# A change to a kernel

A Trainium2 kernel in Tile. Each change is traced through the code before it is run; then its result is given, and at the end why.

## The inputs

From the reference program:

~~~python
D_MODEL = 1024
BATCH = 1
SEQ = 1024
DEPTH = 1
MEM_LEN = 256
N_MIXERS = 4
GROUP_WIDTH = D_MODEL // N_MIXERS
DIL_HEADS = 4
DIL_HEAD_DIM = GROUP_WIDTH // DIL_HEADS
DIL_BRANCHES = ((128, 1), (512, 4), (2048, 16))
ATTN_BLOCK = 128
RET_HEADS = 4
RET_DK = GROUP_WIDTH // RET_HEADS
RET_DV = GROUP_WIDTH // RET_HEADS
RET_CHUNK = 128
GLA_HEADS = 4
GLA_DV = GROUP_WIDTH // GLA_HEADS
GLA_DK = GLA_DV // 2
GLA_GATE_RANK = 16
GLA_TAU = 16.0
GLA_CHUNK = 64
S5_CH = 16
S5_GROUPS = GROUP_WIDTH // S5_CH
S5_STATE = 64
S5_DT_MIN = 1e-3
S5_DT_MAX = 1e-1
MEM_HEADS = 4
MEM_HEAD_DIM = D_MODEL // MEM_HEADS
D_FF = (8 * D_MODEL + 767) // 768 * 256
DEEPNORM_ALPHA = (2 * DEPTH) ** 0.25
DEEPNORM_BETA = (8 * DEPTH) ** -0.25
LN_EPS = 1e-5
NEG_INF = -1e30
D_IN = sum(IN_SIZES)
kernel_name = 'hybrid_dilated_ret_gla_s5_block'
_first_inputs = setup_inputs
_narrow_inputs = setup_inputs
~~~

The reference program's inputs, by name, type and shape:

~~~text
x: float32 [1, 1024, 1024]
mem: float32 [1, 256, 1024]
w_in: float32 [1, 1024, 2832]
ret_gn_g: float32 [1, 256]
gla_w_gate: float32 [1, 16, 128]
gla_b_gate: float32 [1, 128]
gla_gn_g: float32 [1, 256]
s5_a_re: float32 [1, 16, 64]
s5_a_im: float32 [1, 16, 64]
s5_log_dt: float32 [1, 16]
s5_b_re: float32 [1, 16, 64, 16]
s5_b_im: float32 [1, 16, 64, 16]
s5_c_re: float32 [1, 16, 16, 64]
s5_c_im: float32 [1, 16, 16, 64]
s5_d: float32 [1, 16, 16]
s5_w_glu: float32 [1, 256, 256]
s5_b_glu: float32 [1, 256]
w_mix_out: float32 [1, 1024, 1024]
ln_mix_g: float32 [1, 1024]
ln_mix_b: float32 [1, 1024]
w_mem_q: float32 [1, 1024, 1024]
w_mem_kv: float32 [1, 1024, 2048]
w_mem_o: float32 [1, 1024, 1024]
ln_mem_g: float32 [1, 1024]
ln_mem_b: float32 [1, 1024]
w_ff_gate: float32 [1, 1024, 2816]
w_ff_up: float32 [1, 1024, 2816]
w_ff_down: float32 [1, 2816, 1024]
ln_ff_g: float32 [1, 1024]
ln_ff_b: float32 [1, 1024]
~~~

## The kernel

This version passes the check below. Parts that the changes do not touch are left out, as marked.

~~~python
import math
from contextlib import ExitStack
import numpy as np
import concourse.bass as bass
import concourse.tile as tile
from concourse import mybir
F32 = mybir.dt.float32
F32R = mybir.dt.float32r
I32 = mybir.dt.int32
U8 = mybir.dt.uint8
BF16 = mybir.dt.bfloat16
AF = mybir.ActivationFunctionType
ALU = mybir.AluOpType
PSUM = bass.MemoryType.PSUM
P = 128
S = 1024
NT = S // P
D = 1024
KC = D // P
DFF = 2816
NFF = DFF // P
ALPHA = 2.0 ** 0.25
EPS = 1e-5
# ... lines 24 to 33 stand in the diff
        self.tc, self.nc, self.a, self.es = tc, tc.nc, a, ctx
        self.c4 = ctx.enter_context(tc.tile_pool(name="c4", bufs=C4))
        self.cst = ctx.enter_context(tc.tile_pool(name="cst", bufs=1))
        self.sp = ctx.enter_context(tc.tile_pool(name="sp", bufs=4))
        self.wp = ctx.enter_context(tc.tile_pool(name="wp", bufs=1))
        self.psx = ctx.enter_context(ExitStack())
        self.ps = self.psx.enter_context(tc.tile_pool(name="ps", bufs=2, space=PSUM))
        dr = ctx.enter_context(tc.tile_pool(name="ydr", bufs=1, space=bass.MemoryType.DRAM))
        self.ydr = [dr.tile([P, 1024], F32, tag=f"ydr{k}", name=f"ydr{k}") for k in range(9)]
# ... lines 43 to 50 stand in the diff
        self.alt = 0
        self.pe, self.pinned = None, False
        self.wq, self.wi = [], []
        self.t, self.items, self.fi, self.fg = {}, [], 0, None
        z = self.zero = self.half("zero")
        self.nc.gpsimd.memset(z, 0.0)
        self.nc.scalar.activation(out=self.small("warm", [P, 1], bufs=1), in_=z[:, :1], func=AF.Square)
    def pin(self, i):
        if self.pinned and self.pe is not None:
            self.order(i, self.pe)
        self.pe = i
        return i
    def mm(self, *a, **k):
        return self.pin(self.nc.tensor.matmul(*a, **k))
    def tp(self, out, in_):
        return self.pin(self.nc.tensor.transpose(out, in_, self.ident))
    def bank(self, s, n=512):
        return self.ps.tile([P, n], F32, tag="ps", name=self.nm(s))
    def tr(self, s):
        return self.ps.tile([P, 4, P], F32, tag="tr", name=self.nm(s))
    def two(self, s):
        return self.ps.tile([P, 1024], F32, tag="pd", name=self.nm(s))
    def next_w(self, ahead=3):
        while self.wq and len(self.wi) <= ahead:
            self.wi.append(self.loadw(*self.wq.pop(0)))
        return self.wi.pop(0)
    def item(self, name, gen, srcs):
        self.items.append((name, gen, srcs))
# ... lines 79 to 90 left out
    def weave(self, mixer, limit, rate=1.0):
        at = {it[0]: i for i, it in enumerate(self.items)}
# ... lines 93 to 106 left out
    def nm(self, s):
        self.n += 1
        return f"{s}{self.n}"
    def const(self, name, shape, dt=F32, pool=None):
        t = (pool or self.cst).tile(shape, dt, tag=name, name=self.nm(name))
        self.nc.sync.dma_start(t, self.a[name])
        return t
    def big(self, s, dt=F32):
        t = self.c4.tile([P, 1024], dt, tag="c4", name=self.nm(s))
        i = self.nc.gpsimd.memset(t[:, 0:2].bitcast(F32), 0.0)
        if self.touch is not None:
            self.order(i, self.touch)
        self.touch = i
        return t
    def half(self, s, dt=F32):
        return self.sp.tile([P, 512], dt, tag="t2", name=self.nm(s))
    def small(self, s, shape, dt=F32, bufs=4):
        return self.sp.tile(shape, dt, tag=s, name=self.nm(s), bufs=bufs)
    def split(self, hi, lo, src):
        return (self.nc.scalar.copy(out=hi, in_=src),
                self.nc.vector.tensor_tensor(out=lo, in0=src, in1=hi.bitcast(F32), op=ALU.subtract))
    def split_all(self, parts):
        for hi, lo, src in parts:
            self.nc.scalar.copy(out=hi, in_=src)
        for hi, lo, src in parts:
            self.last = self.nc.vector.tensor_tensor(out=lo, in0=src, in1=hi.bitcast(F32), op=ALU.subtract)
    def loadw(self, src, n=1024):
        raw = self.wp.tile([P, WCH], F32, tag="wraw", name=self.nm("wraw"), bufs=3)
        load = self.nc.sync.dma_start(raw[:, :n], src)
        hi = self.wp.tile([P, WCH], F32R, tag="whi", name=self.nm("whi"), bufs=4)
        lo = self.wp.tile([P, WCH], F32R, tag="wlo", name=self.nm("wlo"), bufs=4)
        self.last_load = (load, *self.split(hi[:, :n], lo[:, :n], raw[:, :n]))
# ... lines 139 to 147 left out
    def mm3(self, out, l, r, start, stop, **k):
        mm = self.mm
        mm(out, l[0], r[0], start=start, stop=False, **k)
        mm(out, l[0], r[1], start=False, stop=False, **k)
        mm(out, l[1], r[0], start=False, stop=stop, **k)
# ... lines 153 to 157 left out
    def rsqrt(self, v, n, s):
# ... lines 159 to 164 left out
        if n == 1:
            for last in (False, True):
                ts(out=t, in0=y, scalar1=y, scalar2=v, op0=ALU.mult, op1=ALU.mult)
                if last:
# ... lines 169 to 174 left out
        for last in (False, True):
            nc.vector.tensor_tensor(out=t, in0=y, in1=y, op=ALU.mult)
            nc.vector.tensor_tensor(out=t, in0=t, in1=v, op=ALU.mult)
            if last:
# ... lines 179 to 185 left out
    def bcast_row(self, name):
        t = self.big(name)
        self.gate(self.nc.sync.dma_start(t, self.a[name]), self.last)
        return t
    def residual(self, x, sl, i, ps, scale):
        if i == 0:
            self.acc[id(x)] = self.small("lnacc", [P, 8], bufs=9)
        a = self.acc[id(x)]
        return self.nc.vector.scalar_tensor_tensor(out=x[:, sl], in0=x[:, sl], scalar=scale, in1=ps, op0=ALU.mult,
                                                   op1=ALU.add, accum_out=a[:, i:i + 1])
    def layer_norm(self, x, g, b, n):
        nc = self.nc
        m = self.small("lnm", [P, 1])
        nc.vector.tensor_reduce(out=m, in_=self.acc.pop(id(x))[:, :n], axis=mybir.AxisListType.X, op=ALU.add)
        nc.vector.tensor_scalar(out=m, in0=m, scalar1=-1.0 / D, scalar2=None, op0=ALU.mult)
        sq = self.half("sq").bitcast(BF16)
        v = self.small("lnv", [P, 1])
        nc.scalar.activation(out=sq, in_=x, func=AF.Square, bias=m, scale=1.0, accum_out=v)
        nc.vector.tensor_scalar(out=v, in0=v, scalar1=1.0 / D, scalar2=EPS, op0=ALU.mult, op1=ALU.add)
# ... lines 205 to 216 stand in the diff
                                 accum_out=s[:, i:i + 1])
        nc.vector.tensor_scalar(out=m, in0=a[:, 0:1], scalar1=a[:, 1:2], scalar2=-1.0 / D, op0=ALU.add, op1=ALU.mult)
        nc.vector.tensor_scalar(out=t, in0=m, scalar1=c, scalar2=None, op0=ALU.subtract)
        nc.vector.tensor_scalar(out=t, in0=t, scalar1=t, scalar2=-1.0, op0=ALU.mult, op1=ALU.mult)
        for i in range(2):
            nc.vector.scalar_tensor_tensor(out=x[:, h[i]], in0=x[:, h[i]], scalar=m, in1=g[:, h[i]], op0=ALU.add,
                                           op1=ALU.mult)
        nc.vector.tensor_scalar(out=v, in0=s[:, 0:1], scalar1=s[:, 1:2], scalar2=1.0 / D, op0=ALU.add, op1=ALU.mult)
        nc.vector.tensor_scalar(out=v, in0=v, scalar1=t, scalar2=EPS, op0=ALU.add, op1=ALU.add)
        rs = self.rsqrt(v, 1, "ln")
        if tt < NT - 1:
            nc.scalar.mul(out=x, in_=x, mul=rs)
            nc.gpsimd.tensor_tensor(out=x, in0=x, in1=b, op=ALU.add)
            nc.sync.dma_start(out[tt], x)
        else:
            for i in range(2):
                nc.vector.scalar_tensor_tensor(out=x[:, h[i]], in0=x[:, h[i]], scalar=rs, in1=b[:, h[i]], op0=ALU.mult,
                                               op1=ALU.add)
                nc.sync.dma_start(out[tt][:, h[i]], x[:, h[i]])
# ... lines 236 to 244 left out
    def new_xT(self, s, ks=range(4)):
        return [{k: self.big(s, F32R) for k in ks} for _ in range(2)]
# ... lines 247 to 249 left out
    def mem_load(self):
        m = [[], []]
        for i in range(2):
            raw = self.wp.tile([P, WCH], F32, tag="wraw", name=self.nm("wraw"), bufs=3)
            self.gate(self.nc.sync.dma_start(raw[:, :1024], self.a["memT"][i]), self.last)
            hi, lo = self.big("memh", F32R), self.big("meml", F32R)
            self.split(hi, lo, raw[:, :1024])
            m[0].append(hi)
            m[1].append(lo)
        self.memT = m
    def fill_kv(self):
        m = self.memT
        mem = lambda k: [m[i][k // 4][:, (k % 4) * 256:(k % 4) * 256 + 256] for i in range(2)]
        self.KT = [[self.big("KT", F32R) for _ in range(2)] for _ in range(2)]
        for f in range(8):
            w = self.next_w()
            ps = self.bank("kt", 256)
            for k in range(KC):
                self.mm3(ps, [x[:, k * P:(k + 1) * P] for x in w], mem(k), k == 0, k == KC - 1)
                if k == KC - 1:
                    sl = slice((f % 4) * 256, (f % 4) * 256 + 256)
                    self.split(self.KT[0][f // 4][:, sl], self.KT[1][f // 4][:, sl], ps)
                yield 0.33
        self.V = [[self.big("V", F32R) for _ in range(2)] for _ in range(2)]
        for cg in range(2):
            w = [self.next_w() for _ in range(4)]
            sl = slice(cg * 512, (cg + 1) * 512)
            for mt in range(2):
                ps = self.bank("v")
                for k in range(KC):
                    self.mm3(ps, [x[:, mt * P:(mt + 1) * P] for x in mem(k)],
                             [x[:, (k % 2) * 512:(k % 2) * 512 + 512] for x in w[k // 2]], k == 0, k == KC - 1)
                    if k == KC - 1:
                        self.split(self.V[0][mt][:, sl], self.V[1][mt][:, sl], ps)
                    yield 0.65
    def load_y(self, k):
        raw = self.big("yraw")
        self.gate(self.nc.sync.dma_start(raw, self.ydr[k]), self.late)
        return raw
    def mix_pre(self, hf, anchor):
        raw = [self.big("yraw") for _ in range(2)]
        for k in range(4, 8):
            self.gate(self.nc.sync.dma_start(raw[k // 2 - 2][:, (k % 2) * 512:(k % 2) * 512 + 512],
                                             self.ydr[k][:, hf * 512:(hf + 1) * 512]), anchor)
        self.yT.append(self.new_xT("yT", (2, 3)))
        for k in range(2):
            self.split(self.yT[hf][0][2 + k], self.yT[hf][1][2 + k], raw[k])
    def y_lhs(self, k, tt):
        return [x[:, (tt % 4) * P:(tt % 4 + 1) * P] for x in self.kT(self.yT[tt // 4], k)]
    def mix_part(self, tt, c, w, ks, scale, acc):
        ps = self.bank("mx")
        for k in ks:
            r = [x[:, (k % 2) * 512:(k % 2) * 512 + 512] for x in w[(k - ks[0]) // 2]]
            self.mm3(ps, self.y_lhs(k, tt), r, k == ks[0], k == ks[-1])
            if k == ks[-1]:
                sl = slice(c * 512, (c + 1) * 512)
                if acc:
                    i = self.residual(self.X[tt], sl, c, ps, scale)
                    self.mark = self.mark or i
                else:
                    self.nc.vector.scalar_tensor_tensor(out=self.X[tt][:, sl], in0=self.X[tt][:, sl], scalar=scale,
                                                        in1=ps, op0=ALU.mult, op1=ALU.add)
            yield 0.65
    def fill_mixcd(self):
        self.X = []
        for tt in range(NT):
            self.X.append(self.big("X"))
            self.gate(self.nc.sync.dma_start(self.X[tt], self.a["x"][tt]), self.last)
        for c in range(2):
            w = [self.next_w() for _ in range(2)]
            for tt in range(NT):
                yield from self.mix_part(tt, c, w, range(4, 8), ALPHA, False)
    def fill_mixab(self):
        g, b = self.bcast_row("ln_mix_g"), self.bcast_row("ln_mix_b")
        w = [self.next_w() for _ in range(4)]
        self.x1T = [None, None]
        self.mark = None
        for tt in range(NT):
            if tt % 4 == 0:
# ... lines 329 to 332 left out
                for k in range(4):
                    hi, lo = self.kT(self.yT[hf], k)
                    hi = self.split(hi, lo, yab[k][:, hf * 512:(hf + 1) * 512])[0]
# ... lines 336 to 339 left out
            self.layer_norm(self.X[tt], g, b, 2)
            if tt == 1:
                self.x1T[0] = self.new_xT("x1T")
            if 2 <= tt < 6:
                self.transpose_x(self.X[tt - 2], self.x1T[0], tt - 2)
                yield 0.9
    def fill_q(self, hf, h):
        xT = self.x1T[hf]
        q = self.t[f"q{hf}{h}"] = [self.big("q", F32R) for _ in range(2)]
        ps = self.two("q")
        for f in range(2):
            w = self.next_w()
            for k in range(KC):
                self.mm3(ps[:, f * 512:(f + 1) * 512], [x[:, k * P:(k + 1) * P] for x in w], self.kT(xT, k),
# ... lines 354 to 357 left out
    def mem_scores(self, q, h):
        nc = self.nc
        pp = [self.bank("s").rearrange("p (t m) -> p t m", t=2) for _ in range(2)]
        ps = [pp[t // 2][:, t % 2, :] for t in range(4)]
        for t in range(4):
            for f in range(2):
                ft = 2 * h + f
                self.mm3(ps[t], [x[:, f * 512 + t * P:f * 512 + t * P + P] for x in q],
# ... lines 366 to 368 left out
        for i in range(2):
            nc.vector.tensor_reduce(out=nb[:, 2 * i:2 * i + 2], in_=pp[i], axis=mybir.AxisListType.X, op=ALU.max)
        nc.vector.tensor_scalar(out=nb, in0=nb, scalar1=-1.0 / 16, scalar2=None, op0=ALU.mult)
        pm = self.big("pm").rearrange("p (t m) -> p t m", t=4)
        for t in range(4):
            nc.scalar.activation(out=pm[:, t, :], in_=ps[t], func=AF.Exp,
                                 bias=nb[:, t:t + 1], scale=1.0 / 16, accum_out=l[:, t:t + 1])
# ... lines 376 to 378 left out
    def mem_turn(self, pm):
        pT = [self.big("pT", F32R) for _ in range(2)]
        ps = [self.tr("pt") for _ in range(2)]
# ... lines 382 to 384 left out
        for mt in range(2):
            sl = slice(mt * 512, (mt + 1) * 512)
            self.split(pT[0][:, sl], pT[1][:, sl], ps[mt].rearrange("p a b -> p (a b)"))
        return pT
    def mem_pv(self, pT, h):
        o = [self.big("oT", F32R) for _ in range(2)]
        ps = self.two("pv")
        ps = [ps[:, :512], ps[:, 512:]]
        for dt in range(2):
            for mt in range(2):
                c = h * 256 + dt * P
                self.mm3(ps[dt], [self.V[i][mt][:, c:c + P] for i in range(2)],
# ... lines 397 to 399 left out
    def mem_heads(self, hf):
# ... lines 401 to 411 left out
        o.append(self.mem_pv(pT, 0))
# ... lines 413 to 418 left out
        o.append(self.mem_pv(pT, 1))
# ... lines 420 to 422 left out
        o.append(self.mem_pv(pT, 2))
# ... lines 424 to 427 left out
        w, ps = [self.next_w() for _ in range(4)], self.two("wo")
# ... lines 429 to 434 left out
        o.append(self.mem_pv(pT, 3))
        for i in range(2):
            oT[i].append(o[3][i])
# ... lines 438 to 444 left out
    def xt(self, t):
        if self.xr is None:
            self.transpose_x(self.X[t], self.x1T[t // 4], t)
        else:
            self.x2_turn(t)
    def x2_turn(self, t):
        th, c0 = t // 4, (t % 4) * P
        for kh in range(2):
            if t % 4 == 0:
                self.xr[kh, th] = [self.big("xr") for _ in range(2)]
            ps = self.tr("xt")
            for k in range(4):
                kk = 4 * kh + k
                self.tp(ps[:, k, :], self.X[t][:, kk * P:(kk + 1) * P])
# ... lines 459 to 463 left out
    def x2_version(self, name, src):
        v = self.xv[name] = [[self.big("xv", F32R) for _ in range(2)] for _ in range(2)]
        for kp in range(2):
            self.split(v[0][kp], v[1][kp], src[kp])
    def x2_sums(self):
        tt = lambda e, o, a, b, op: [e.tensor_tensor(out=o[i], in0=a[i], in1=b[i], op=op) for i in range(2)]
        v = self.nc.vector
        b11, b12, b21, b22 = [self.xr[q] for q in ((0, 0), (0, 1), (1, 0), (1, 1))]
        tt(v, b11, b12, b11, ALU.subtract)
        self.x2_version("T1", b11)
        tt(v, b11, b22, b11, ALU.subtract)
        self.x2_version("T2", b11)
        self.qu = [self.big(n) for n in ("gq", "gu2")]
        tt(v, b12, b22, b12, ALU.subtract)
        self.x2_version("B22", b22)
        tt(v, b21, b21, b11, ALU.subtract)
        self.x2_version("T3", b12)
        self.x2_version("T4", b21)
        self.xr = None
    def o_part(self, ps, oT, w, t, ks):
        for k in ks:
            lhs = [oT[i][k // 2][:, (k % 2) * 512 + t * P:(k % 2) * 512 + t * P + P] for i in range(2)]
            r = [x[:, (k % 2) * 512:(k % 2) * 512 + 512] for x in w[k // 2]]
            self.mm3(ps[:, t * 512:(t + 1) * 512], lhs, r, k == 0, k == KC - 1)
    def fill_o(self, hf):
# ... lines 489 to 492 left out
        for c in range(2):
            if c:
                w = [self.next_w() for _ in range(4)]
            for t in range(4) if c else (2, 0, 3):
                tt = 4 * hf + t
                if t == 0 and not c:
                    for i in range(2):
                        self.o_part(pair, oT, w, i, range(6, KC))
                    for i in range(2):
                        self.residual(self.X[tt + i], slice(0, 512), 0, pair[:, i * 512:(i + 1) * 512], ALPHA)
# ... lines 503 to 506 left out
                ps = self.bank("wo")
                for k in range(KC):
                    lhs = [oT[i][k // 2][:, (k % 2) * 512 + t * P:(k % 2) * 512 + t * P + P] for i in range(2)]
                    r = [x[:, (k % 2) * 512:(k % 2) * 512 + 512] for x in w[k // 2]]
                    self.mm3(ps, lhs, r, k == 0, k == KC - 1)
                    if k == KC - 1:
                        self.residual(self.X[tt], slice(c * 512, (c + 1) * 512), c, ps, ALPHA)
                        if c:
                            self.layer_norm(self.X[tt], *self.lnm, 2)
                            self.nc.sync.dma_start(self.xdr[tt], self.X[tt])
# ... lines 517 to 538 left out
    def down_sums(self, i):
        nc = self.nc
        raw = [self.big("dw") for _ in range(2)]
        for r, f in zip(raw, (i, i + NPAIR)):
            nc.sync.dma_start(r, self.a["w_down"][f])
        (b11, b12), (b21, b22) = [(q[:, :512], q[:, 512:]) for q in raw]
        for n, o, x, y in (("T1", b11, b12, b11), ("T3", b12, b22, b12), ("T2", b22, b22, b11), ("T4", b21, b21, b22)):
            nc.gpsimd.tensor_tensor(out=o, in0=x, in1=y, op=ALU.subtract)
            nc.sync.dma_start(self.tdr[i][n], o)
    def versions(self, *raws):
        hi = self.wp.tile([P, WCH], F32R, tag="whi", name=self.nm("whi"), bufs=4)
        lo = self.wp.tile([P, WCH], F32R, tag="wlo", name=self.nm("wlo"), bufs=4)
        for c, raw in zip((0, 512), raws) if len(raws) > 1 else ((0, raws[0]),):
            n = raw.shape[-1]
            self.split(hi[:, c:c + n], lo[:, c:c + n], raw)
        return hi, lo
    def gu_stream(self):
        nc, g = self.nc, self.nc.gpsimd
        wt = lambda: self.wp.tile([P, WCH], F32, tag="wraw", name=self.nm("wraw"), bufs=3)
# ... lines 558 to 560 left out
        def sub(o, x, y, op=ALU.subtract):
            g.tensor_tensor(out=o, in0=x, in1=y, op=op)
        for i in range(NFIRST):
            for q in range(2):
                yield self.versions(load(wt(), i, q))
        for i in range(NPAIR):
            r11 = load(wt(), i, 0)
            if i >= NFIRST:
                yield self.versions(r11)
# ... lines 570 to 572 left out
            s1 = new("gs")
            sub(s1, r21, r22, ALU.add)
            if i >= NFIRST:
                yield self.versions(r12)
            s2 = new("gs")
            sub(s2, s1, r11)
            yield self.versions(s1)
            sub(r21, r11, r21)
            sub(r12, r12, s2)
            yield self.versions(s2)
            yield self.versions(r12)
            yield self.versions(r21)
            yield self.versions(r22)
    def more_v(self, n):
        while len(self.vi) < n:
            v = next(self.vs, None)
            if v is None:
                break
            self.vi.append(v)
    def next_v(self, ahead=2):
        self.more_v(ahead + 1)
        return self.vi.pop(0)
    def gu_prod(self, ps, name, start):
        w, x = self.next_v(), self.xv[name]
        for m in range(2):
            for k in range(4):
                c = m * 512 + k * P
                self.mm3(ps[m], [q[:, c:c + P] for q in w], [q[k // 2][:, (k % 2) * 512:(k % 2) * 512 + 512] for q in x],
                         start and k == 0, k == 3, skip_group_check=True)
            yield m
    def gu_first(self, i, e1=None, mid=None):
        nc, e1 = self.nc, e1 or self.big("ge")
        c, h = [self.bank("gc") for _ in range(2)], self.half("h")
        for m in self.gu_prod(c, "B11", True):
            nc.scalar.copy(out=e1[:, m * 512:m * 512 + 512], in_=c[m])
        if mid:
            mid()
        for m in self.gu_prod(c, "B21", False):
# ... lines 611 to 614 left out
        return e1, h
    def gu_rest(self, i, e1, h):
        nc, v, g = self.nc, self.nc.vector, self.nc.gpsimd
        a, b = [[self.bank(q) for _ in range(2)] for q in ("ga", "gb")]
        q, u = self.qu if i == 0 else [self.big(n) for n in ("gq", "gu2")]
        H = lambda t, m: t[:, m * 512:m * 512 + 512]
        tt = lambda e, o, x, y, op=ALU.add: e.tensor_tensor(out=o, in0=x, in1=y, op=op)
        def finish(t, m, src):
            tt(v, H(t, m), src[m], H(t, m))
            if m == 0:
                nc.scalar.activation(out=H(t, 0), in_=H(t, 0), func=AF.Silu)
            else:
                tt(v, H(t, 0), H(t, 0), H(t, 1), ALU.mult)
        for m in self.gu_prod(b, "T1", True):
            tt(v, H(q, m), b[m], H(e1, m))
        for m in self.gu_prod(a, "T2", True):
            tt(v, H(u, m), a[m], H(e1, m))
        for m in self.gu_prod(b, "B22", False):
            finish(u, m, b)
        for m in self.gu_prod(a, "T3", False):
            finish(q, m, a)
        a11, a21, a22, a12 = h, H(u, 0), H(q, 0), H(e1, 0)
        d = self.hdr[i]
# ... lines 638 to 671 stand in the diff
        self.psx.close()
        self.ps = self.psx.enter_context(self.tc.tile_pool(name="pf", bufs=8, space=PSUM, reuse_waits="tile"))
        self.bank = lambda s: self.ps.tile([P, 512], F32, tag="b", name=self.nm(s))
        self.tr = lambda s: self.bank(s).rearrange("p (a b) -> p a b", a=4)
        e = [self.big("ge") for _ in range(NFIRST)]
        f = [self.gu_first(0, e[0])]
        self.xt(6)
        def mid():
            self.xt(7)
            self.g0 = [self.big(n) for n in ("gr", "gr", "gs", "gs")]
            self.x2_sums()
        f.append(self.gu_first(1, e[1], mid))
        f.append(self.gu_first(2, e[2]))
        for i in range(NPAIR):
# ... lines 686 to 742 stand in the diff
        self.xh[k], self.xl[k] = self.big("xh", F32R), self.big("xl", F32R)
        for hf in range(2):
            sl = slice(hf * 512, (hf + 1) * 512)
            i = (eng.dma_start(raw[:, sl], self.a["xT"][k][:, sl]), nc.scalar.copy(out=self.xh[k][:, sl], in_=raw[:, sl]),
                 nc.vector.tensor_tensor(
                     out=self.xl[k][:, sl], in0=raw[:, sl], in1=self.xh[k][:, sl].bitcast(F32), op=ALU.subtract))
            if k < 2:
                self.chain(i)
                if hf == 0:
                    self.w0.append(self.next_w(0))
                    self.chain(self.last_load)
    def chain(self, ins):
        if self.prev is not None:
            for i, e in zip(ins, self.prev):
                self.order(i, e)
        self.prev = ins
    def xm(self, k, sl):
        return [self.xh[k][:, sl], self.xl[k][:, sl]]
    def proj_first(self):
# ... lines 762 to 764 left out
        acc = [self.two("p0"), self.two("p0"), [self.bank("p0"), self.bank("p0")]]
        acc = [[a[:, :512], a[:, 512:]] for a in acc[:2]] + acc[2:]
        warm = self.tr("warm").rearrange("p a b -> p (a b)")
        for _ in range(4):
# ... lines 769 to 773 left out
        with ExitStack() as es:
# ... lines 775 to 777 left out
            for k in range(KC):
# ... lines 779 to 783 left out
                for f in range(3):
                    for hf in range(2):
                        c = (k % 2 * 384 if k >= 2 else 0) + f * P
                        self.mm3(acc[f][hf], [x[:, c:c + P] for x in w],
                                 self.xm(k, slice(hf * 512, (hf + 1) * 512)), k == 0, k == KC - 1)
            self.s5_setup()
        self.su = []
        for f in range(2):
# ... lines 792 to 795 left out
            self.su.append(t)
            self.nc.sync.dma_start(self.sur[f][:, 3 * P:], t)
        t = self.big("gq")
        for hf in range(2):
            self.last = self.nc.scalar.copy(out=t[:, hf * 512:(hf + 1) * 512], in_=acc[2][hf])
        self.nc.sync.dma_start(self.ydr[8], t)
    def ev_q(self, name):
        t = [None, None]
        self.t[name] = t
        def evac(hf, ps):
            if hf == 0:
                t[:] = [self.big("q", F32R) for _ in range(2)]
            sl, r = slice(hf * 512, (hf + 1) * 512), [slice(0, 64), slice(64, 128)]
            self.split_all([[t[h][r[h], sl], t[h][r[1 - h], sl], ps[r[h]]] for h in range(2)])
        return evac
    def ev_k(self, name):
        res = [None, None, None]
        self.t[name] = res
        def evac(hf, ps):
# ... lines 815 to 817 left out
            sl = slice(hf * 512, (hf + 1) * 512)
            r = [slice(0, 64), slice(64, 128)]
# ... lines 820 to 823 left out
    def ev_fm(self, name, i):
        def evac(hf, ps):
            if hf == 0:
                self.t.setdefault(name, {})[i] = self.big(name)
            self.last = self.copy(self.t[name][i][:, hf * 512:(hf + 1) * 512], ps)
        return evac
    def fill_fm(self, evacs, pre=None):
        if pre:
            pre()
        for evac in evacs:
            w = self.next_w()
            for hf in range(2):
                ps = self.bank("fm")
                for k in range(KC):
                    self.mm3(ps, [x[:, k * P:(k + 1) * P] for x in w], self.xm(k, slice(hf * 512, (hf + 1) * 512)),
# ... lines 839 to 842 left out
    def fill_v(self, name, n):
        c = 4 if n == 256 else 3
        w = [self.next_w() for _ in range(-(-KC // c))]
        out = []
        for tt in range(NT):
            if tt % 4 == 0:
                out.append(self.big(name))
            ps = self.bank(name, n)
            for k in range(KC):
                self.mm3(ps, self.xm(k, slice(tt * P, (tt + 1) * P)),
                         [x[:, (k % c) * n:(k % c + 1) * n] for x in w[k // c]], k == 0, k == KC - 1)
                if k == KC - 1:
                    o = out[tt // 4][:, (tt % 4) * 256:(tt % 4 + 1) * 256]
                    if n > 256:
                        self.last = self.nc.scalar.copy(out=o, in_=ps[:, :256])
                        self.nc.scalar.copy(out=self.glow[:, tt, :], in_=ps[:, 256:])
                    else:
                        self.last = self.centred(o, ps)
                    self.t[name] = [out[q // 4][:, (q % 4) * 256:(q % 4 + 1) * 256] for q in range(tt + 1)]
                yield 0.34
    def centred(self, out, src):
# ... lines 864 to 866 left out
        nc.vector.tensor_reduce(out=m, in_=g(src), axis=mybir.AxisListType.X, op=ALU.add)
        nc.vector.tensor_scalar(out=m, in0=m, scalar1=-1.0 / 64, scalar2=None, op0=ALU.mult)
        return nc.vector.tensor_tensor(out=g(out), in0=g(src), in1=m.unsqueeze(2).to_broadcast([P, 4, 64]), op=ALU.add)
    def dilated(self, f):
        nc = self.nc
        yield from ("dv", f"q{f}", f"k{f}")
        q, k, v = self.t[f"q{f}"], self.t[f"k{f}"], self.t["dv"]
        Z = []
        for h in range(2):
            z = self.big("Z")
            nc.sync.dma_start(z, self.a["dil_bias"][2 * f + h])
            Z.append(z)
        pb, tb = [self.big("dp") for _ in range(2)], [self.big("dpT") for _ in range(3)]
        y = self.big("ya")
        st, l, o, rl = {}, {}, {}, {}
        def scores(j):
# ... lines 883 to 886 left out
            s = st[j] = self.two("ds")
            for c0 in range(0, n, 512):
                c1 = min(n, c0 + 512)
                r, qt = slice(64 * h, 64 * h + 64), slice(i * P, (i + 1) * P)
# ... lines 891 to 894 left out
            nc.vector.tensor_tensor_reduce(out=p[:, :n], in0=s[:, :n], in1=Z[h][:, 1024 - n:],
                                           scale=0.125, scalar=-3e38, op0=ALU.add, op1=ALU.max, accum_out=m)
            nc.vector.tensor_scalar(out=m, in0=m, scalar1=-1.0, scalar2=None, op0=ALU.mult)
            nc.scalar.activation(out=p[:, :n], in_=p[:, :n], func=AF.Exp, bias=m, scale=1.0,
                                 accum_out=l[i][:, h:h + 1])
        def turn(j):
            i = j // 2
            p, pT, t = pb[j % 2], tb[j % 3], st.pop(j)
# ... lines 903 to 908 left out
        def values(i):
            if i % 4 == 0:
                o[i // 4], rl[i // 4] = self.tr("do"), self.half("drl")
# ... lines 912 to 919 left out
        def back(q):
            t, r = self.tr("dy"), self.half("dr")
# ... lines 922 to 940 left out
    def silu_gate(self, g, gn):
        nc = self.nc
        for f in range(2):
            for hf in range(2):
                x = g[f][:, hf * 512:(hf + 1) * 512]
                t = self.half("gate")
                nc.scalar.activation(out=t, in_=x, func=AF.Tanh, scale=0.5)
# ... lines 948 to 950 left out
    def head_turn(self, s):
        x = self.half("oT").rearrange("p (z a n) -> p z a n", z=2, a=2)[:, 0]
        self.nc.scalar.copy(out=x, in_=s[:, :, 256:384])
        return x
    def head_part(self, tt, oT, view, xo):
# ... lines 956 to 963 left out
        sl = slice((tt % 4) * 256, (tt % 4 + 1) * 256)
        last = nc.scalar.copy(out=view(x[:, sl]), in_=src)
        sq = self.hsq[:, sl]
        nc.scalar.activation(out=view(sq), in_=src, func=AF.Square)
        nc.vector.tensor_reduce(out=v[:, (tt % 4) * 4:(tt % 4) * 4 + 4], in_=sq.rearrange("p (g e) -> p g e", e=64),
                                axis=mybir.AxisListType.X, op=ALU.add)
        return last
    def head_norm(self, x, v, scale=None):
# ... lines 972 to 975 left out
        s4 = lambda q: q.unsqueeze(1).to_broadcast([P, 4, 4])
        if scale is not None:
            nc.vector.tensor_tensor(out=g4(v), in0=g4(v), in1=s4(scale[1]), op=ALU.mult)
        nc.vector.tensor_scalar(out=v, in0=v, scalar1=1.0 / 64, scalar2=EPS, op0=ALU.mult, op1=ALU.add)
        rs = self.rsqrt(v, 16, "hn")
        if scale is not None:
            nc.vector.tensor_tensor(out=g4(rs), in0=g4(rs), in1=s4(scale[0]), op=ALU.mult)
        return nc.vector.tensor_tensor(out=x3, in0=x3, in1=b16(rs), op=ALU.mult)
    def head_out(self, x, gate, y, hf):
        sl = slice(hf * 512, (hf + 1) * 512)
# ... lines 986 to 993 left out
    def retention(self):
# ... lines 995 to 998 left out
        self.gate(nc.sync.dma_start(dec[:, :526], self.a["ret_dec"]), self.last)
        kd, g128, sc = dec[:, 512:516], dec[:, 516:518], (dec[:, 518:522], dec[:, 522:526])
        R = self.big("R")
        self.gate(nc.gpsimd.memset(R[:, :128], 0.0), self.last)
        kdt = [self.big("kdt") for _ in range(2)]
# ... lines 1004 to 1014 left out
        for tt in range(NT - 1):
            if tt + 1 < NT - 1:
# ... lines 1017 to 1023 left out
        for tt in range(NT - 1):
            for f in range(2):
                a, b = tt * P + f * 64, (tt + 1) * P + f * 64
                last = nc.vector.scalar_tensor_tensor(out=R[:, b:b + 64], in0=R[:, a:a + 64], scalar=g128[:, f:f + 1],
# ... lines 1028 to 1034 left out
        self.mix_pre(0, last)
        y = [self.big("yb") for _ in range(2)]
        st, xo = {}, {}
        def scores(tt):
            sl = slice(tt * P, (tt + 1) * P)
            s = self.two("rs").rearrange("p (a n) -> p a n", a=2)
            for h in range(4):
                r = slice(64 * (h % 2), 64 * (h % 2) + 64)
                c = (h // 2) * P
                self.mm(s[:, h % 2, c:c + P], k[h // 2][r, sl], q[h // 2][r, sl], start=True, stop=True)
            w = self.half("rw")
            nc.vector.tensor_tensor(out=w.rearrange("p (a n) -> p a n", a=2), in0=s[:, :, :256],
                                    in1=dec[:, :512].rearrange("p (a n) -> p a n", a=2), op=ALU.mult)
            st[tt] = s, w
        def values(tt):
            sl = slice(tt * P, (tt + 1) * P)
            s, w = st.pop(tt)
            for i in range(2 if tt else 1):
                for h in range(4):
                    a, j = h % 2, h // 2
                    r, c = slice(64 * a, 64 * a + 64), (a * 2 + j) * P
# ... lines 1056 to 1061 left out
            st[tt] = self.head_turn(s)
        def back(tt):
            self.late = self.head_part(tt, st.pop(tt), lambda o: o.rearrange("p (j a e) -> p a j e", j=2, a=2), xo)
# ... lines 1065 to 1068 left out
        for tt in range(NT):
            if tt + 1 < NT:
# ... lines 1071 to 1078 left out
        end = back(NT - 1)
# ... lines 1080 to 1084 left out
    def gla(self):
# ... lines 1086 to 1099 left out
        for i in range(2):
            ps = self.two("gz")[:, :512]
            sl = slice(i * 512, (i + 1) * 512)
            self.mm(ps, wg, gT[:16, sl], start=True, stop=True)
            z = self.half("gz")
            nc.scalar.activation(out=z, in_=ps, func=AF.Abs, bias=bg, scale=1.0)
            nc.scalar.activation(out=z, in_=z, func=AF.Exp, scale=-1.0)
            nc.scalar.activation(out=z, in_=z, func=AF.Ln, bias=1.0, scale=1.0)
            nc.vector.tensor_scalar(out=la[:, sl], in0=ps, scalar1=bg, scalar2=0.0, op0=ALU.add, op1=ALU.min)
            anchor = nc.vector.tensor_tensor(out=la[:, sl], in0=la[:, sl], in1=z, op=ALU.subtract)
# ... lines 1110 to 1114 left out
        qi, ke, kd = [self.big("qi") for _ in range(2)], None, la
        nc.scalar.activation(out=eb, in_=b, func=AF.Exp, scale=1.0 / 16)
        for i in range(2):
            self.gate(nc.gpsimd.memset(qi[i], 0.0), anchor)
        for h in range(4):
            r = slice(32 * h, 32 * h + 32)
# ... lines 1121 to 1123 left out
        nc.scalar.activation(out=ke, in_=b, func=AF.Exp, scale=-1.0 / 16)
# ... lines 1125 to 1127 left out
        dcy = self.small("gdcy", [P, 16], bufs=1)
        nc.scalar.activation(out=dcy, in_=b3[:, :, 63], func=AF.Exp, scale=1.0 / 16)
        nc.vector.tensor_tensor(out=la.rearrange("p (c n) -> p c n", n=64), in0=bl.to_broadcast([P, 16, 64]),
                                in1=b3, op=ALU.subtract)
        nc.scalar.activation(out=la, in_=la, func=AF.Exp, scale=1.0 / 16)
# ... lines 1133 to 1144 left out
        R = self.big("gR")
        self.gate(nc.gpsimd.memset(R[:, :64], 0.0), anchor)
        for c in range(15):
            r = slice(64 * (c % 2), 64 * (c % 2) + 64)
# ... lines 1149 to 1161 left out
        y = [self.big("yc") for _ in range(2)]
        att = self.big("gatt")
        self.gate(nc.gpsimd.memset(att, 0.0), anchor)
        st, xo = {}, {}
        def scores(tt):
            sl = slice(tt * P, (tt + 1) * P)
            s = self.two("gs").rearrange("p (a n) -> p a n", a=2)
            for h in range(4):
                r = slice(64 * (h // 2), 64 * (h // 2) + 64)
# ... lines 1171 to 1174 left out
            st[tt] = s, w
        def values(tt):
            s, w = st.pop(tt)
# ... lines 1178 to 1181 left out
            for e in range(2):
                for h in range(4):
                    a, j = h // 2, h % 2
                    r, c = slice(64 * a, 64 * a + 64), (2 * tt + e) * 64
                    self.mm(s[64 * j:64 * j + 64, a, 256 + 64 * e:320 + 64 * e], R[r, c:c + 64], qi[j][r, c:c + 64],
                            start=False, stop=e == 1, tile_position=(64 * a, 64 * j))
            st[tt] = self.head_turn(s)
        def back(tt):
            self.head_part(tt, st.pop(tt), lambda o: o.rearrange("p (a c) -> p a c", a=2), xo)
# ... lines 1191 to 1195 left out
        for tt in range(NT):
            if tt + 1 < NT:
# ... lines 1198 to 1205 left out
        back(NT - 1)
# ... lines 1207 to 1209 left out
    def exp_precise(self, x, n, s):
# ... lines 1211 to 1217 left out
        v.tensor_scalar(out=k, in0=k, scalar1=M, scalar2=None, op0=ALU.subtract)
# ... lines 1219 to 1228 left out
    def sincos(self, ph, m, fh, fl, sn, cs, anchor=None):
# ... lines 1230 to 1233 left out
        v.tensor_scalar(out=sn, in0=ph, scalar1=M, scalar2=M, op0=ALU.add, op1=ALU.subtract)
        v.tensor_tensor(out=ph, in0=ph, in1=sn, op=ALU.subtract)
        v.tensor_tensor(out=sn, in0=fl, in1=m, op=ALU.mult)
        v.tensor_tensor(out=ph, in0=ph, in1=sn, op=ALU.add)
        v.tensor_scalar(out=sn, in0=ph, scalar1=M, scalar2=M, op0=ALU.add, op1=ALU.subtract)
        v.tensor_tensor(out=ph, in0=ph, in1=sn, op=ALU.subtract)
        v.scalar_tensor_tensor(out=cs, in0=ph, scalar=-1.0, in1=ph, op0=ALU.mult, op1=ALU.max)
        self.nc.scalar.activation(out=sn, in_=ph, func=AF.Sin, scale=6.283185)
        self.nc.scalar.activation(out=cs, in_=cs, func=AF.Sin, scale=-6.283185, bias=self.halfpi)
    def s5_setup(self):
        nc = self.nc
        v = nc.vector
        keep = ("fh", "fl", "r8")
        def t(q, *sh):
            if q in keep:
                return self.small("s5" + q, [P] + list(sh), bufs=1)
# ... lines 1250 to 1259 left out
        v.tensor_scalar(out=k, in0=k, scalar1=M, scalar2=None, op0=ALU.subtract)
# ... lines 1261 to 1268 left out
        v.tensor_scalar(out=fh, in0=fh, scalar1=3072.0, scalar2=None, op0=ALU.subtract)
        v.tensor_tensor(out=fl, in0=f, in1=fh, op=ALU.subtract)
# ... lines 1271 to 1297 left out
        v.tensor_tensor(out=fi, in0=fi, in1=x, op=ALU.subtract)
# ... lines 1299 to 1305 left out
        v.tensor_tensor(out=bb[0], in0=bb[0], in1=y, op=ALU.subtract)
# ... lines 1307 to 1314 left out
        for g in range(2):
            r = slice(64 * g, 64 * g + 64)
# ... lines 1317 to 1319 left out
    def s5_powers(self, src, t0, j0, neg, s, eng):
# ... lines 1321 to 1324 left out
        for i in range(2):
# ... lines 1326 to 1334 left out
            for g in range(2):
                r = slice(64 * g, 64 * g + 64)
                o = w4[r, :, :, 16 * g:16 * g + 16]
                if i == 0:
                    v.tensor_tensor(out=o, in0=a4[r], in1=b4[r], op=ALU.subtract)
                elif neg:
                    v.scalar_tensor_tensor(out=o, in0=a4[r], scalar=-1.0, in1=b4[r], op0=ALU.mult, op1=ALU.subtract)
                else:
                    v.tensor_tensor(out=o, in0=a4[r], in1=b4[r], op=ALU.add)
            out.append(w)
        return out
    def s5_tables(self, h):
# ... lines 1347 to 1351 left out
        for i in range(2):
# ... lines 1353 to 1360 left out
            Vw.append(o)
# ... lines 1362 to 1365 left out
        ks = self.half("sKt")
# ... lines 1367 to 1373 left out
        self.s5t.append((Vw, K.rearrange("p (b a c) -> p a b c", a=4, b=2), Cp))
# ... lines 1375 to 1388 left out
    def s5_scan(self, h, Vw, D, rot):
# ... lines 1390 to 1399 left out
        z, zz, s, xs = [self.big("s5z") for _ in range(4)]
        zr, zi, ta, tb = r3(z[:, :512]), r3(z[:, 512:]), r3(zz[:, :512]), r3(zz[:, 512:])
        tt = lambda o, a, b, op: v.tensor_tensor(out=o, in0=a, in1=b, op=op)
# ... lines 1403 to 1413 left out
        tt(zi, zi, tb, ALU.subtract)
# ... lines 1415 to 1419 left out
        lo, hi = slice(0, P - 1), slice(1, P)
        tt(ta, cs, sr, ALU.mult)
        tt(tb, sn, si, ALU.mult)
        tt(xr[:, :, hi], ta[:, :, lo], tb[:, :, lo], ALU.subtract)
# ... lines 1424 to 1436 left out
    def s5_outer(self, h, yp, Cp, X):
# ... lines 1438 to 1440 left out
        tt = lambda o, a, b, op: v.tensor_tensor(out=o, in0=a, in1=b, op=op)
        for tq in range(2):
            for t in range(4):
                for i in range(2):
                    for jj in range(4):
                        self.mm(yp[32 * jj:32 * jj + 32, tq, t, :], C4[i][:, jj, 4 * tq + t, :], X[i][:, jj, :],
                                start=False, stop=i == 1 and t == 3, tile_position=(0, 32 * jj))
        for tq in range(2):
            sl = slice(tq * 512, (tq + 1) * 512)
            yv, u = self.half("s5y"), self.half("s5u")
# ... lines 1451 to 1455 left out
            nc.scalar.activation(out=u, in_=u, func=AF.Tanh, scale=0.7978845608028654)
            v.scalar_tensor_tensor(out=su[:, sl], in0=u, scalar=1.0, in1=yv, op0=ALU.add, op1=ALU.mult)
    def s5_glu(self, D):
        nc, v, g2 = self.nc, self.nc.vector, self.su
        y = D[0:2]
        for f in range(2):
# ... lines 1462 to 1464 left out
            for tq in range(2):
                sl = slice(tq * 512, (tq + 1) * 512)
                for k in range(2):
                    self.mm(ps[:, sl], self.wglu[:, k, f * P:(f + 1) * P], g2[k][:, sl], start=k == 0, stop=k == 1)
            for tq in range(2):
                sl = slice(tq * 512, (tq + 1) * 512)
                th = self.half("s5t")
# ... lines 1472 to 1543 left out
    def items_all(self):
        a = self.a
        dv = [(a["w_dv"][i][:, :min(3, KC - 3 * i) * 272], min(3, KC - 3 * i) * 272) for i in range(3)]
# ... lines 1547 to 1602 left out
def host(i):
# ... lines 1604 to 1624 left out
    for nm in ("ln_mix", "ln_mem", "ln_ff"):
# ... lines 1626 to 1642 left out
    st = lambda q: q.reshape(8, 2, 64, -1).transpose(1, 2, 0, 3).reshape(P, -1)
# ... lines 1644 to 1664 left out
~~~

## The check

Each version is built for the chip and then run in the instruction-level simulator with its race detector on. The run must end, and the outputs must be finite and agree with the reference within bounds. A version can fail by a data race, a semaphore race, a deadlock, NaN or inf, wrong values, a read of memory that it has not written, or a refusal by the build. The simulator fills memory that was never written with NaN and refuses most reads of bytes that still belong to an earlier tile. Tile gives a tile its slot at its first write; tiles of one tag take their slots in the order in which the code first writes them, while other ready work may be reordered; a deadlock over slots is found when the kernel is built.

## Change 1, to the kernel above

~~~diff
--- before.py
+++ after.py
@@ -24,10 +24,8 @@
 WCH = 1024
 C4 = 37
 NPAIR = NFF // 2
-NST = NPAIR - 2
 NFIRST = 3
 HV = ("A11", "A12", "A22", "S1", "S2", "S3", "S4")
-HC = ("A11", "A12", "A21", "A22")
 SUW = 1024 + 3 * P
 class Kernel:
     def __init__(self, ctx, tc, a):
@@ -43,8 +41,8 @@
         self.sur = [dr.tile([P, SUW], F32, tag=f"sur{k}", name=f"sur{k}") for k in range(2)]
         dt = lambda n, w: dr.tile([P, w], F32, tag=n, name=n)
         self.xdr = [dt(f"xdr{t}", 1024) for t in range(NT)]
-        self.hdr = [{q: dt(f"h{q}{i}", 512) for q in (HV if i < NST else HC)} for i in range(NPAIR)]
-        self.tdr = [{q: dt(f"t{q}{i}", 512) for q in ("T1", "T2", "T3", "T4")} for i in range(NST)]
+        self.hdr = [{q: dt(f"h{q}{i}", 512) for q in HV} for i in range(NPAIR)]
+        self.tdr = [{q: dt(f"t{q}{i}", 512) for q in ("T1", "T2", "T3", "T4")} for i in range(NPAIR)]
         self.n = 0
         self.touch = None
         self.acc = {}
@@ -205,12 +203,11 @@
         rs = self.rsqrt(v, 1, "ln")
         nc.vector.scalar_tensor_tensor(out=x, in0=x, scalar=m, in1=g, op0=ALU.add, op1=ALU.mult)
         nc.vector.scalar_tensor_tensor(out=x, in0=x, scalar=rs, in1=b, op0=ALU.mult, op1=ALU.add)
-    def last_norm(self, tt, g, b, out):
+    def last_norm(self, tt, g, b, out, h):
         nc, x = self.nc, self.X[tt]
         a = self.acc.pop(id(x))
         c, m, t, v = [a[:, i:i + 1] for i in range(2, 6)]
         sq, s = self.half("sq").bitcast(BF16), a[:, 6:8]
-        h = [slice(0, 512), slice(512, 1024)]
         nc.vector.tensor_scalar(out=c, in0=a[:, 0:1], scalar1=-1.0 / 512, scalar2=None, op0=ALU.mult)
         for i in range(2):
             nc.scalar.activation(out=sq[:, h[i]], in_=x[:, h[i]], func=AF.Square, bias=c, scale=1.0,
@@ -638,34 +635,29 @@
         st = lambda n, t: nc.sync.dma_start(d[n], t)
         st("A11", a11)
         st("A22", a22)
-        if i < NST:
-            s1, s2, s3, s4 = H(q, 1), self.half("s2"), H(u, 1), H(e1, 1)
-            tt(g, s1, a21, a22)
-            st("S1", s1)
-            tt(g, s2, s1, a11, ALU.subtract)
-            st("S2", s2)
-            tt(g, s3, a11, a21, ALU.subtract)
-            st("S3", s3)
-        else:
-            st("A21", a21)
+        s1, s2, s3, s4 = H(q, 1), self.half("s2"), H(u, 1), H(e1, 1)
+        tt(g, s1, a21, a22)
+        st("S1", s1)
+        tt(g, s2, s1, a11, ALU.subtract)
+        st("S2", s2)
+        tt(g, s3, a11, a21, ALU.subtract)
+        st("S3", s3)
         for m in self.gu_prod(a, "T4", False):
             finish(e1, m, a)
         st("A12", a12)
-        if i < NST:
-            tt(g, s4, a12, s2, ALU.subtract)
-            st("S4", s4)
-    def down_stream(self):
-        nc = self.nc
-        wd = self.a["w_down"]
-        for an, bn in self.DOWN:
-            for i in range(NST):
-                r = self.wp.tile([P, WCH], F32, tag="wraw", name=self.nm("wraw"), bufs=3)
-                nc.sync.dma_start(r[:, :512], self.hdr[i][an])
-                b = self.tdr[i][bn] if bn[0] == "T" else wd[i + (bn[1] == "2") * NPAIR][
-                    :, (bn[2] == "2") * 512:(bn[2] == "2") * 512 + 512]
-                nc.sync.dma_start(r[:, 512:], b)
-                yield self.versions(r)
-    DOWN = [("S1", "T1"), ("A11", "B11"), ("S2", "T2"), ("S4", "B22"), ("S3", "T3"), ("A22", "T4"), ("A12", "B21")]
+        tt(g, s4, a12, s2, ALU.subtract)
+        st("S4", s4)
+    def down_raw(self, i, an, bn):
+        nc, r = self.nc, self.wp.tile([P, WCH], F32, tag="wraw", name=self.nm("wraw"), bufs=3)
+        nc.sync.dma_start(r[:, :512], self.hdr[i][an])
+        b = self.tdr[i][bn] if bn[0] == "T" else self.a["w_down"][i + (bn[1] == "2") * NPAIR][
+            :, (bn[2] == "2") * 512:(bn[2] == "2") * 512 + 512]
+        nc.sync.dma_start(r[:, 512:], b)
+        return r
+    def down_stream(self, names):
+        for an, bn in names:
+            for i in range(NPAIR):
+                yield self.versions(self.down_raw(i, an, bn))
     def ffn(self, out):
         nc = self.nc
         self.vi, self.vs = [], self.gu_stream()
@@ -686,57 +678,54 @@
             if i >= 2:
                 self.down_sums(i - 2)
             self.gu_rest(i, *(f[i] if i < NFIRST else self.gu_first(i)))
+        for i in range(NPAIR - 2, NPAIR):
+            self.down_sums(i)
         self.xv = None
         self.X = []
         for t in range(NT):
             self.X.append(self.big("X"))
             nc.sync.dma_start(self.X[t], self.xdr[t])
         g, b = self.bcast_row("ln_ff_g"), self.bcast_row("ln_ff_b")
-        self.vs = self.down_stream()
-        hs = [slice(0, 512), slice(512, 1024)]
-        def product(ps, start, evict):
-            for i in range(NST):
+        self.vs = self.down_stream([("A11", "B11"), ("S2", "T2"), ("A12", "B21"), ("S1", "T1"), ("S4", "B22"),
+                                    ("S3", "T3")])
+        hs, X, kept = [slice(0, 512), slice(512, 1024)], self.X, []
+        def keep(i):
+            raw = self.down_raw(i, "A22", "T4")
+            kept.append([self.big("dv", F32R) for _ in range(2)])
+            self.split(*kept[-1], raw)
+        def add(x, sl, ps, scale):
+            nc.vector.scalar_tensor_tensor(out=x[:, sl], in0=x[:, sl], scalar=scale, in1=ps, op0=ALU.mult, op1=ALU.add)
+        def product(ps, start, evict, ahead=()):
+            for i in range(NPAIR):
                 w = self.next_v()
+                if i in ahead:
+                    keep(len(kept))
                 for j in range(4):
                     self.mm3(ps[j], [q[:, j * P:(j + 1) * P] for q in w], [q[:, 512:] for q in w],
-                             start and i == 0, i == NST - 1, skip_group_check=True)
-                    if i == NST - 1:
-                        x, sl, scale = evict(j)
-                        nc.vector.scalar_tensor_tensor(out=x[:, sl], in0=x[:, sl], scalar=scale, in1=ps[j],
-                                                       op0=ALU.mult, op1=ALU.add)
-        L = []
-        def last(i, f, q):
-            hv, wv = [[self.big("dv", F32R) for _ in range(2)] for _ in range(2)]
-            raw = [self.big("dr") for _ in range(2)]
-            for t in range(2):
-                nc.sync.dma_start(raw[0][:, hs[t]], self.hdr[i][f"A{t + 1}{q}"])
-            nc.sync.dma_start(raw[1], self.a["w_down"][f])
-            self.split(*hv, raw[0])
-            self.split(*wv, raw[1])
-            L.append((hv, wv))
-        X = self.X
+                             start and i == 0, i == NPAIR - 1, skip_group_check=True)
+                    if i == NPAIR - 1:
+                        evict(j, ps[j])
+        def low(j, ps):
+            self.residual(X[j], hs[1], 1, ps, 1.0)
+            self.last_norm(j, g, b, out, hs)
+        def high(j, ps):
+            self.residual(X[4 + j], hs[1], 0, ps, 1.0)
+            add(X[4 + j], hs[0], ps, ALPHA)
+        ac = [self.bank("da") for _ in range(4)]
+        product(ac, True, lambda j, ps: add(X[j], hs[0], ps, ALPHA))
+        product(ac, False, lambda j, ps: add(X[j], hs[1], ps, ALPHA))
         r = [self.bank("dr") for _ in range(4)]
-        product(r, True, lambda j: (X[4 + j], hs[1], ALPHA))
-        ac = [self.bank("da") for _ in range(4)]
-        product(ac, True, lambda j: (X[j], hs[0], ALPHA))
-        last(NST, NST, 1)
-        product(ac, False, lambda j: (X[j], hs[1], ALPHA))
-        last(NST, NST + NPAIR, 2)
-        product(r, False, lambda j: (X[j], hs[1], 1.0))
-        last(NST + 1, NST + 1, 1)
-        product(ac, False, lambda j: (X[4 + j], hs[1], 1.0))
-        last(NST + 1, NST + 1 + NPAIR, 2)
-        product(ac, False, lambda j: (X[4 + j], hs[0], ALPHA))
+        product(r, True, lambda j, ps: self.residual(X[j], hs[0], 0, ps, 1.0))
         r = [self.bank("dr") for _ in range(4)]
-        product(r, True, lambda j: (X[j], hs[0], 1.0))
-        for tt in range(NT):
-            for nh in range(2):
-                ps = self.bank("dn")
-                for i, (hv, wv) in enumerate(L):
-                    self.mm3(ps, [x[:, tt * P:(tt + 1) * P] for x in hv], [x[:, hs[nh]] for x in wv],
-                             i == 0, i == len(L) - 1)
-                self.residual(X[tt], hs[nh], nh, ps, 1.0)
-            self.last_norm(tt, g, b, out)
+        product(r, True, lambda j, ps: add(X[4 + j], hs[1], ps, ALPHA), (2, 5, 8))
+        product(r, False, low, (1, 4, 7, 10))
+        product(ac, False, high, (2, 5, 8, 10))
+        for j in range(4):
+            ps = self.bank("dn")
+            for i, q in enumerate(kept):
+                self.mm3(ps, [x[:, j * P:(j + 1) * P] for x in q], [x[:, 512:] for x in q], i == 0, i == NPAIR - 1)
+            self.residual(X[4 + j], hs[0], 1, ps, 1.0)
+            self.last_norm(4 + j, g, b, out, hs[::-1])
     def load_xk(self, k, eng):
         nc = self.nc
         raw = self.big("xraw")
~~~

### Trace

1. Hunks in order.
 - Constants: `NST` and `HC` go; `HV` serves every pair.
 - DRAM: `hdr` gets seven `HV` tiles for all 11 pairs; `tdr` grows from 9 entries to 11.
 - `last_norm` takes the half order `h` as an argument.
 - `gu_rest`: S1 to S4 are formed and stored for every i; A21 is no longer stored.
 - `down_raw` is split out of `down_stream`, on tag `wraw`; the stream takes a list of names.
 - `ffn`: `down_sums(9)` and `down_sums(10)` are added, the products are reordered, A22·T4 is prefetched into 22 `c4` tiles (`kept`), the tail `dn` shrinks to four banks, and `low` and `high` evict with row sums.

2. Are all names written before they are read? NFF = 2816/128 = 22, so NPAIR = 11. The loop calls `down_sums(i - 2)` for i = 2..10, giving 0..8; `range(NPAIR - 2, NPAIR)` adds 9 and 10, so all `tdr[0..10]` are stored. `gu_rest` stores A11, A22, S1, S2, S3, A12, S4 for i = 0..10. The consumers read A11, S2, A12, S1, S4, S3 and A22, each in `HV`; A21 has no reader left. DRAM tile names such as `hA1110` and `hS110` stay distinct because the A names share one length and the S names another. No printed line still names `NST`, `HC` or `DOWN`; left-out lines cannot be checked.

3. S terms for i = 9 and 10. `s1 = H(q, 1)` is overwritten after `finish(q, 1, a)` has folded H(q,1) into H(q,0). `s3 = H(u, 1)` follows the B22 loop's fold. `s4 = H(e1, 1)` is written after the T4 loop's `finish(e1, m, a)`. The GpSimd operands are all SBUF tiles. `s2` takes one of four `t2` slots and is last read for S4 and its store, before the next pair's `h`, so at the end only h and s2 are held.

4. Does the new order still give the right algebra? `down_sums` yields T1 = B12-B11, T3 = B22-B12, T2 = B22-T1, T4 = B21-T2. S1 = A21+A22, S2 = S1-A11, S3 = A11-A21, S4 = A12-S2. The needed results:
 - C11 = A11B11 + A12B21
 - C12 = A11B11 + S2T2 + S1T1 + S4B22
 - C22 = A11B11 + S2T2 + S3T3 + S1T1
 - C21 = A11B11 + S2T2 + S3T3 + A22T4

 By hand: `ac` = A11B11 goes to X[j] hs0 with ALPHA; then `ac` += S2T2 goes to X[j] hs1 with ALPHA. First `r` = A12B21 goes to X[j] hs0 with 1.0, completing C11. New `r` = S1T1 goes to X[4+j] hs1 with ALPHA; `r` += S4B22 goes to X[j] hs1 with 1.0, completing C12. `ac` += S3T3 goes to X[4+j] hs1 with 1.0 (C22 complete) and to hs0 with ALPHA. `dn` = A22T4 goes to hs0 with 1.0, completing C21. Each quarter gets ALPHA exactly once, and the stream list matches the call order.

5. Row sums. `residual` makes a new `lnacc` when i == 0. For X[j], index 0 is hs0 after A12B21 and index 1 is hs1 in `low`; both are the final values of their half. For X[4+j], index 0 is hs1 in `high` and index 1 is hs0 in the tail. Is the norm consistent for the second set? The call passes `hs[::-1]`, so `c`, from a[:,0], belongs to h[0] = hs1. The shift is common to both halves, m comes from the total, and variance subtracts (m-c)²; g, b and the output use the same slices, so nothing is swapped. Eight `lnacc` tiles fit in 9 slots.

6. PSUM. Pool `pf` has eight `b` slots. `ac` takes 4 and first `r` takes 4. Second `r` is first written after the four `residual` reads of first `r`, so 4 slots come free. `dn` needs 4 one by one; second `r` was released by `low` and `ac` by `high`. Does `ac` survive the three products between its second and third use? It stays live, no other tile shares its banks, and the Trainium skill's PSUM page states that only TensorE instructions change has_written bits and that a `first_mm` clears them only in its own bank. `start and i == 0` is true only in the first `ac` product, so later ones add. Hardware allows a synchronised read of the partial sum, and Tile orders the DVE read against the next write.

7. Counts of streams. Six products of 11 consume 66 versions; the generator yields 6 × 11 = 66. `keep` runs (2,5,8), (1,4,7,10), (2,5,8,10): 3 + 4 + 4 = 11, with `keep(len(kept))` giving 0..10. Thus `kept` holds every A22·T4 pair before the tail, and `i == NPAIR - 1` closes each `dn` group.

8. Could slots deadlock? `next_v` holds at most three versions queued; version n+2 reuses the `whi` slot of n-2, whose matmuls precede it in the code. `wraw` has 3 slots, and each raw from `down_raw` is split immediately, in `versions` or in `keep`, so a fourth such write waits only on earlier splits. In `c4`, 8 X, 2 rows and 22 `dv` make 32 of 37, and the earlier tiles have all had their last accessor. At the trailing `down_sums`, 28 `xv` tiles plus e1, q, u and four `dw` make 35. The memset order through `self.touch` follows code order.

9. Operands. `down_raw` fills both 512-column halves before the split of 1024 columns into `F32R` tiles. The tail uses `x[:, j * P:(j + 1) * P]` (A22 tokens 512..1023, tile 4+j) and `x[:, 512:]` (T4), giving [128,512], one bank. `high` reads `ps` twice on VectorE, one PSUM input each.

10. `low` norms X[0..3] while later products run: nothing later writes X[0..3], since `high` and the tail touch only X[4+j]. The `sq` half and `rsqrt` smalls rotate as before, and the store of `out[tt]` follows the GpSimd add by a tracked dependency. Two more pairs by the seven-product form change rounding only slightly.

11. Weighing: no fault was met. The riskiest access is the third use of `ac` after three intervening products; `start and i == 0` with start False, and its own four live banks, close it. The prefetch closes at 11 kept pairs and 32 slots. The forecast is that the version passes; the remaining doubt is left-out lines and slot behaviour.

Verdict before the run: it passes the check (chance of passing: 88 in 100).

### Result

The version passed the check. It also gave the right result on a Trainium2 chip.

## Why change 1 passed

A near version produced NaN or inf:

~~~text
NonfiniteError: tT29_205 has 65536 nan elements, 100%
~~~

From that version to this one:

~~~diff
--- before.py
+++ after.py
@@ -679,4 +679,6 @@
                 self.down_sums(i - 2)
             self.gu_rest(i, *(f[i] if i < NFIRST else self.gu_first(i)))
+        for i in range(NPAIR - 2, NPAIR):
+            self.down_sums(i)
         self.xv = None
         self.X = []
~~~

The easiest place to break was pairs 9 and 10 of `tdr`. The old code ran `down_sums` for 0 to 8 only, inside the loop over `i >= 2`, and sent the last two pairs through `last`. The new `down_stream` runs every product over `range(NPAIR)`, so it reads T1, T2 and T3 of all 11 pairs, and `keep` reads T4 of all 11. The line that keeps it right is `for i in range(NPAIR - 2, NPAIR):` followed by `self.down_sums(i)`, which stores entries 9 and 10.

The near version lacks just those two lines. Its message names `tT29_205`: by `dt(f"t{q}{i}", 512)` that is T2 of pair 9, and 65536 is 128 × 512, the whole tile. It is also the first missing tile the stream meets: `("A11", "B11")` reads only `hdr` and `w_down`, and `("S2", "T2")` comes next. The rule comes from the check's text and the message: memory never written holds NaN. Here it shows as a nonfinite DRAM tile. The rest holds as well: each output quarter receives its products with `ALPHA` once, and of the three `ac` products only the first passes `start` True.

The trace in hindsight. The forecast was right. Step 2 decided it: the loop gives 0 to 8, the added lines 9 and 10. Recounted: 66 versions from six products of 11, 3 + 4 + 4 = 11 kept pairs, 8 + 2 + 22 = 32 slots, seven versions of four tiles = 28 `xv`. Step 11 ranks the third use of `ac` as riskiest, while the near run broke at the `tdr` entries that step 2 had closed. The claim in step 8 that earlier `c4` tiles had their last accessor rested partly on left-out lines; the pass settles that doubt, and the one in step 2 about left-out uses of the removed names. The chip run also gave the right result.

To carry over. When a change extends a consumer loop to entries that a special tail used to handle, list the indices the producer loop really reaches, including any that lag behind by an offset such as `i - 2`, and check that each is stored before its first read.
